# Multi-layer transformer forward pass over 512 tokens of width 1024

A Trainium2 kernel in Tile, and a series of changes to it. Each change is traced through the code, then its result is given.

The kernel keeps the residual stream in four tiles h[0] to h[3] of 128 tokens each and a transposed copy, split into a high and a low F32R part, in CA (and later CB). Weights arrive by DMA through unit, where ScalarE makes the high part wh and VectorE the low part wl, and mm3 adds three products per block into a PSUM tile of tag mm. Two layers run mixer1 followed by ffn1 with layer norm; the later blocks use RMS norm, mixer_a, mixer_b, ffn2 and ple. Small steps that need not run at once, such as the gain multiply of layer_norm, wait as closures in the list later until run_later. Tile derives all semaphores from the order of reads and writes in the code and gives each tile its slot at its first write.

## The inputs

The reference program's inputs, by name, type and shape:

~~~text
x: float32 [1, 512, 1024]
w_in: float32 [2, 1024, 2594]
cmp_pos: float32 [2, 2, 32, 64]
cmp_w1: float32 [2, 2, 2048, 64]
cmp_w2: float32 [2, 2, 64, 64]
gla_w_gate2: float32 [2, 16, 192]
gla_b_gate: float32 [2, 192]
gla_norm_g: float32 [2, 384]
pool_w: float32 [2, 4, 64, 64]
pool_scale: float32 [2, 256]
w_out: float32 [2, 1024, 1024]
ln1_g: float32 [2, 1024]
ln1_b: float32 [2, 1024]
w_up: float32 [2, 1024, 4096]
w_down: float32 [2, 4096, 1024]
ln2_g: float32 [2, 1024]
ln2_b: float32 [2, 1024]
p_2: float32 [2, 1, 512, 256]
norm_g_2: float32 [2, 8, 1024]
ffn_wi_2: float32 [2, 2, 1024, 5632]
ffn_wo_2: float32 [2, 2, 2816, 1024]
ple_proj_2: float32 [2, 256, 1024]
ple_gate_2: float32 [2, 1024, 1024]
a_wqkv_2: float32 [1, 1024, 4608]
a_wo_2: float32 [1, 512, 1024]
b_wqkv_2: float32 [1, 1024, 1536]
b_wo_2: float32 [1, 1024, 1024]
b_sink_2: float32 [1, 16]
c_wqkv_2: float32 [0, 1024, 3072]
c_wo_2: float32 [0, 1024, 1024]
c_rpb_2: float32 [0, 16, 15, 31]
~~~

## The kernel

This version passes the check below. Parts that the changes do not touch are left out, as marked.

~~~python
from contextlib import ExitStack
import numpy as np
import concourse.bacc as _bacc
import concourse.bass as bass
import concourse.tile as _tile
from concourse import mybir
from concourse._compat import with_exitstack
from concourse.bass_utils import run_bass_kernel_spmd
F32 = mybir.dt.float32
F32R = mybir.dt.float32r
BF16 = mybir.dt.bfloat16
I32 = mybir.dt.int32
AF = mybir.ActivationFunctionType
OP = mybir.AluOpType
AX = mybir.AxisListType
PSUM = bass.MemoryType.PSUM
S, D = 512, 1024
NT = S // 128
KT = D // 128
ALPHA = 4 ** 0.25
NEG = -1e30
FF1, FF2 = 4096, 2816
P_IN = 2594
GLA0 = 1170
POOL_W = (2, 4, 8, 16)
RAW, WHL = 3, 4
XRAW, XWHL = 3, 2
RS1 = 1 + 3.2e-7
HP = 300
HPA = 100
OMM, SMM = 0, 0
HT, HF, HN = 1, 1, 5
AF_ = (0, 1, 4, 5)
AR = (0, 1, 2, 3)
HPB = 300
POPS = (1, 1, 2, 2)
POPB = 2
# ... lines 38 to 41 left out
    def rope(tok):
        ang = (tok.astype(f)[:, :, None] * inv).astype(f).astype(np.float64)
        c, s = np.cos(ang).astype(f), np.sin(ang).astype(f)
        return np.concatenate([c, c], -1), np.concatenate([-s, s], -1)
# ... lines 46 to 80 left out
def dap(x, off, dims):
    return bass.AP(tensor=x.tensor, offset=x.offset + off, ap=[list(d) for d in dims])
@with_exitstack
def tile_kernel(ctx: ExitStack, tc, a, out, stop=None):
    nc = tc.nc
    pe, act, dve, pool_e, sp = nc.tensor, nc.scalar, nc.vector, nc.gpsimd, nc.sync
    def mk(es, name, bufs, space=None):
        kw = {"space": space} if space else {}
        return es.enter_context(tc.tile_pool(name=name, bufs=bufs, **kw))
# ... lines 90 to 93 left out
    def open_extra():
        es = ExitStack()
        extra.extend((mk(es, "xraw", XRAW), mk(es, "xwhl", XWHL)))
        es.callback(extra.clear)
        return es
# ... lines 99 to 107 left out
    cst = cp.tile([128, 384], F32, name="cst")
# ... lines 109 to 115 left out
    def axt(name="ax", pool=None):
        if pool is None:
            turn[0] += 1
            pool = (ax, sx)[turn[0] % 2]
        return pool.tile([128, 512], F32, tag="ax", name=name)
    def mmt(name="mm"):
        return mm.tile([128, 512], F32, tag="mm", name=name)
    def split(h, l, src):
        act.copy(h, src)
        dve.tensor_tensor(l, src, h, OP.subtract)
    def unit(srcs, shape, gk=None):
        n = int(np.prod(shape[1:]))
        turn[1] += 1
        rp, wp = raw_p, w_p
        if extra:
            rp = extra[0] if turn[1] % (RAW + XRAW) < XRAW else raw_p
            wp = extra[1] if turn[1] % (WHL + XWHL) < XWHL else w_p
        raw = rp.tile([128, 1024], F32, tag="raw", name="raw")
        v = raw[:, :2 * n]
        if len(shape) == 3:
            d = v.rearrange("p (a b c) -> p a b c", a=2, b=shape[1])
            for i, src in enumerate(srcs):
                sp.dma_start(d[:, i], src)
        else:
            sp.dma_start(v.rearrange("p (a b) -> p a b", a=2), srcs)
        wh = wp.tile([128, 1024], F32R, tag="wh", name="wh")[:, :2 * n]
        wl = wp.tile([128, 1024], F32R, tag="wl", name="wl")[:, :2 * n]
        with ExitStack() as es:
            if hold:
                for ins in hold.pop(0):
                    es.enter_context(tc.issue_after(ins))
            if gk is None:
                split(wh, wl, v)
            else:
                for i in range(2):
                    sl = slice(i * n, i * n + n)
                    gv = gT[:, gk[1] + i, gk[0]:gk[0] + 1]
                    act.activation(wh[:, sl], v[:, sl], AF.Copy, scale=gv)
                    dve.scalar_tensor_tensor(wl[:, sl], v[:, sl], gv, wh[:, sl], op0=OP.mult, op1=OP.subtract)
        return (wh.rearrange("p (a b) -> p a b", a=2), wl.rearrange("p (a b) -> p a b", a=2))
    def mm3(ps, sh, sl, mh, ml, start, stop):
        pe.matmul(ps, sh, mh, start=start, stop=False)
        pe.matmul(ps, sl, mh, start=False, stop=False)
        pe.matmul(ps, sh, ml, start=False, stop=stop)
    def rsqrt(src, n, mul, eps):
        x = s_p.tile([128, n], F32, tag="rsx", name="rsx")
        dve.tensor_scalar(x, src, mul, eps, op0=OP.mult, op1=OP.add)
        return rsqrt_of(x, n)
    def rsqrt_of(x, n, post=1.0):
        y, b, xa, xb = (s_p.tile([128, n], F32, tag="rs" + i, name="rs" + i) for i in "ybpq")
# ... lines 166 to 169 left out
        for xi, c2, c1, f in steps:
            if n == 1:
                dve.scalar_tensor_tensor(b, y, xi[:, 0:1], y, op0=OP.mult, op1=OP.mult)
            else:
                dve.tensor_tensor(b, y, y, OP.mult)
                dve.tensor_tensor(b, b, xi, OP.mult)
            mark["dve"] = dve.scalar_tensor_tensor(y, b, c1 * f, y, op0=OP.add, op1=OP.mult)
        return y
    def bcast_row(row_ap, n, tag="g"):
        t = g_p.tile([128, n], F32, tag=tag, name=tag)
        sp.dma_start(t, dap(row_ap, 0, [[0, 128], [1, n]]))
        return t
    gT = cp.tile([128, KT, 24], F32, name="gT")
    def load_gains():
        grow = t_p.tile([24, D], F32, tag="t4", name="grow")
        sp.dma_start(grow[0:16, :], a["norm_g_2"].rearrange("l n d -> (l n) d"))
        for i, nm in enumerate(("ln1_g", "ln1_b", "ln2_g", "ln2_b")):
            sp.dma_start(grow[16 + 2 * i:18 + 2 * i, :], a[nm])
        def turned():
            gps = axt()
            for k in range(KT):
                pe.transpose(gps[:, k * 24:(k + 1) * 24], grow[:, k * 128:(k + 1) * 128], ident[:24, :24])
            dve.tensor_copy(gT.rearrange("p k n -> p (k n)"), gps[:, :KT * 24])
        later.append(turned)
    def load_mask(dst, c0):
        for c in range(0, dst.shape[1], 512):
            n = min(512, dst.shape[1] - c)
            v = t_p.tile([128, 512], F32, tag="gv", name="mskf")[:, :n]
            sp.dma_start(v, a["c_msk"][:, c0 + c:c0 + c + n])
            dve.tensor_copy(dst[:, c:c + n], v)
    def xT_tiles(p):
        return (p.tile([128, KT, S], F32R, tag="xh", name="xh"),
                p.tile([128, KT, S], F32R, tag="xl", name="xl"))
    def part_T(src, t, xT, k0, n):
        ps = axt().rearrange("p (j c) -> p j c", j=4)[:, :n]
        for j in range(n):
            pe.transpose(ps[:, j, :], src[:, j * 128:(j + 1) * 128], ident)
        split(xT[0][:, k0:k0 + n, t * 128:(t + 1) * 128], xT[1][:, k0:k0 + n, t * 128:(t + 1) * 128], ps)
    def to_T(src, t, xT, gi=None, bi=None):
        for q in range(2):
            ps = axt().rearrange("p (j c) -> p j c", j=4)
            for j in range(4):
                k = q * 4 + j
                pe.transpose(ps[:, j, :], src[:, k * 128:(k + 1) * 128], ident)
            v = ps
            if gi is not None:
                v = t_p.tile([128, 4, 128], F32, tag="gv", name="gv")
                for j in range(4):
                    k = q * 4 + j
                    bias = 0.0 if bi is None else gT[:, k, bi:bi + 1]
                    act.activation(v[:, j, :], ps[:, j, :], AF.Identity, bias=bias,
                                   scale=gT[:, k, gi:gi + 1])
            split(xT[0][:, q * 4:q * 4 + 4, t * 128:(t + 1) * 128],
                  xT[1][:, q * 4:q * 4 + 4, t * 128:(t + 1) * 128], v)
    def nat_tok(x, k, t):
        return x[:, k, t * 128:(t + 1) * 128]
    def perm_tok(x, k, t):
        return x[:, k, t:S:4]
    def gemm_T(xT, wsrc, shape, cons, sel=nat_tok, nk=KT, gi=None, pre=None):
        n = int(np.prod(shape[1:]))
        pss = [mm.tile([128, 512], F32, tag="mm", name="mm") for _ in range(NT)]
        for ku in range(nk // 2):
            wh, wl = unit(wsrc(ku), shape, None if gi is None else (gi, 2 * ku))
            for t in range(NT):
                if pre and ku == 0:
                    pre(t)
                for j in range(2):
                    k = ku * 2 + j
                    mm3(pss[t][:, :n], sel(xT[0], k, t), sel(xT[1], k, t), wh[:, j], wl[:, j],
                        k == 0, k == nk - 1)
        for t in range(NT):
            cons(t, pss[t][:, :n])
    def gemm_steps(xT, wsrc, shape, cons, gi=None):
        n = int(np.prod(shape[1:]))
        us, pss = {}, {}
        def step(hf, ku):
            if ku == 0:
                for t in (2 * hf, 2 * hf + 1):
                    pss[t] = mmt()
            if hf == 0:
                us[ku] = unit(wsrc(ku), shape, None if gi is None else (gi, 2 * ku))
# ... lines 251 to 258 left out
        return [lambda hf=hf, ku=ku: step(hf, ku) for hf in range(2) for ku in range(KT // 2)]
    def cols(w, c0, n, ld):
        return lambda ku: dap(w, ku * 256 * ld + c0, [[ld, 128], [128 * ld, 2], [1, n]])
    def down_group(*args, **kw):
        for step in down_steps(*args, **kw):
            step()
    def down_steps(hid, w, row0, first, last, init, done, gi=None, us=None):
        us = {} if us is None else us
        def get(cc, u):
            r = row0 + u * 256
            if (cc, r) not in us:
                us[cc, r] = unit(dap(w, r * D + cc * 512, [[D, 128], [128 * D, 2], [1, 512]]), (2, 512),
                                 None if gi is None else (gi, r // 128))
            return us[cc, r]
        order = [(t, cc) for t in range(NT) for cc in range(2)] if last else \
                [(t, cc) for cc in range(2) for t in range(NT)]
        def step(t, cc):
            ps = mm.tile([128, 512], F32, tag="mm", name="mm")
            for f, (hh, hl) in enumerate(hid):
                wh, wl = get(cc, f // 2)
                mm3(ps, hh[:, t * 128:(t + 1) * 128], hl[:, t * 128:(t + 1) * 128],
                    wh[:, f % 2], wl[:, f % 2], f == 0, f == len(hid) - 1)
            sl = slice(cc * 512, cc * 512 + 512)
            if first:
                init(t, cc, sl, ps)
            else:
                dve.tensor_tensor(acc[t][:, sl], acc[t][:, sl], ps, OP.add)
            if last and cc == 1:
                done(t)
        return [lambda t=t, cc=cc: step(t, cc) for t, cc in order]
    def tiles(C, k0, k1):
        return [(C[0][:, k, :], C[1][:, k, :]) for k in range(k0, k1)]
    acc = [None] * NT
    h = [None] * NT
    def new_acc(t):
        acc[t] = a_p.tile([128, D], F32, tag="acc", name="acc")
    def init_res(t, cc, sl, ps):
        if cc == 0:
            new_acc(t)
        dve.scalar_tensor_tensor(acc[t][:, sl], h[t][:, sl], ALPHA, ps, op0=OP.mult, op1=OP.add)
    def init_copy(t, cc, sl, ps):
        if cc == 0:
            new_acc(t)
        act.copy(acc[t][:, sl], ps)
    def layer_norm(t, xT, gi, bi, g_b, b_b):
        st = s_p.tile([128, 12], F32, tag="bn", name="bn")
        mv = s_p.tile([128, 2], F32, tag="mv", name="mv")
        for q in range(2):
            dve.bn_stats(st[:, q * 6:q * 6 + 6], acc[t][:, q * 512:(q + 1) * 512])
        dve.bn_aggr(mv, st)
        if xT is None:
            dve.scalar_tensor_tensor(h[t], acc[t], mv[:, 0:1], g_b, op0=OP.subtract, op1=OP.mult)
            r = rsqrt(mv[:, 1:2], 1, 1.0, 1e-5)
            dve.scalar_tensor_tensor(h[t], h[t], r, b_b, op0=OP.mult, op1=OP.add)
            return
        r = rsqrt(mv[:, 1:2], 1, 1.0, 1e-5)
        dve.tensor_scalar(h[t], acc[t], mv[:, 0:1], r, op0=OP.subtract, op1=OP.mult)
        to_T(h[t], t, xT, gi, bi)
        def rest():
            dve.tensor_tensor(h[t], h[t], g_b, OP.mult)
            dve.tensor_tensor(h[t], h[t], b_b, OP.add)
        later.append(rest)
    later = []
    def run_later():
        for f in later:
            f()
        later.clear()
    def rms(src, post=1.0):
        ss = s_p.tile([128, 2], F32, tag="ss", name="ss")
        for q in range(2):
            scr = t_p.tile([128, 512], BF16, tag="gv", name="scr")
            act.activation(scr, src[:, q * 512:(q + 1) * 512], AF.Square, scale=D ** -0.5, accum_out=ss[:, q:q + 1])
        x = s_p.tile([128, 1], F32, tag="rsx", name="rsx")
        dve.scalar_tensor_tensor(x, ss[:, 0:1], 1e-6, ss[:, 1:2], op0=OP.add, op1=OP.add)
        return rsqrt_of(x, 1, post)
    def rms_T(t, xT):
        r = rms(h[t])
        xn = acc[t]
        for q in range(2):
            mark["act"] = act.activation(xn[:, q * 512:(q + 1) * 512], h[t][:, q * 512:(q + 1) * 512], AF.Copy,
                                         scale=r)
        if t == HT:
            hold[:] = [()] * HF + [(mark["dve"].ins, mark["act"].ins)] * HN
        to_T(xn, t, xT)
    def rms_add(t, y, g_b, post):
        yg = t_p.tile([128, D], F32, tag="t4", name="yg")
        r = rms(y, post)
        for q in range(2):
            sl = slice(q * 512, q * 512 + 512)
            dve.tensor_tensor(yg[:, sl], y[:, sl], g_b[:, sl], OP.mult)
        for q in range(2):
            sl = slice(q * 512, q * 512 + 512)
            dve.scalar_tensor_tensor(h[t][:, sl], yg[:, sl], r, h[t][:, sl], op0=OP.mult, op1=OP.add)
    def finish():
        for t in range(NT):
            sp.dma_start(out[t * 128:(t + 1) * 128, :], h[t])
    def hid_slot(C, s, f):
        return C[0][:, s * 4 + f, :], C[1][:, s * 4 + f, :]
    def ffn1(l, xT, C, tmp_p, done):
        w = a["w_up"][l]
        def up(g, halves):
            pss = [mm.tile([128, 512], F32, tag="mm", name="mm") for _ in range(4)]
            us = [None] * 4
            for hf in range(halves):
                n = S // halves
                ts = slice(hf * n, hf * n + n)
                for ku in range(4):
                    if hf == 0:
                        us[ku] = unit(dap(w, ku * 256 * FF1 + g * 512,
                                          [[FF1, 128], [128 * FF1, 2], [1, 512]]), (2, 512))
                    wh, wl = us[ku]
                    for f in range(4):
                        fs_ = slice(f * 128, f * 128 + 128)
                        for j in range(2):
                            k = ku * 2 + j
                            xh, xl = xT[0][:, k, ts], xT[1][:, k, ts]
                            o = pss[f][:, ts]
                            pe.matmul(o, wh[:, j, fs_], xh, start=k == 0, stop=False)
                            pe.matmul(o, wh[:, j, fs_], xl, start=False, stop=False)
                            pe.matmul(o, wl[:, j, fs_], xh, start=False, stop=k == 7)
            hid = []
            for f in range(4):
                rl = tmp_p.tile([128, S], F32, tag="rl", name="rl")
                act.activation(rl, pss[f], AF.Relu)
                dve.tensor_tensor(rl, rl, rl, OP.mult)
                hh, hl = hid_slot(C, g % 2, f)
                split(hh, hl, rl)
                hid.append((hh, hl))
            return hid
        def dn(g, hid):
            down_group(hid, a["w_down"][l], g * 512, g == 0, g == G - 1, init_res, done)
        G = FF1 // 512
# ... lines 391 to 398 left out
    def ffn2(l, e, xT, C, tmp_p, done, gi):
        w = a["ffn_wi_2"][l, e]
        ld = 2 * FF2
        def up(c, halves, g, f0):
            pss = [mm.tile([128, 512], F32, tag="mm", name="mm") for _ in range(4)]
            us = [None] * 4
            for hf in range(halves):
                n = S // halves
                ts = slice(hf * n, hf * n + n)
                for ku in range(4):
                    if hf == 0:
                        us[ku] = unit([dap(w, (ku * 256 + i * 128) * ld + c * 256,
                                           [[ld, 128], [FF2, 2], [1, 256]]) for i in range(2)], (2, 2, 256), (gi, 2 * ku))
                    wh, wl = us[ku]
                    for i, c0 in enumerate((0, 256, 128, 384)):
                        fs_ = slice(c0, c0 + 128)
                        for j in range(2):
                            k = ku * 2 + j
                            xh, xl = xT[0][:, k, ts], xT[1][:, k, ts]
                            o = pss[i][:, ts]
                            pe.matmul(o, wh[:, j, fs_], xh, start=k == 0, stop=False)
                            pe.matmul(o, wh[:, j, fs_], xl, start=False, stop=False)
                            pe.matmul(o, wl[:, j, fs_], xh, start=False, stop=k == 7)
            hid = []
            for f in range(2):
                sg = tmp_p.tile([128, S], F32, tag="rl", name="rl")
                act.activation(sg, pss[2 * f], AF.Silu)
                dve.tensor_tensor(sg, sg, pss[2 * f + 1], OP.mult)
                hh, hl = hid_slot(C, g % 2, f0 + f)
                split(hh, hl, sg)
                hid.append((hh, hl))
            return hid
        groups = [[0], [1, 2], [3, 4], [5, 6], [7, 8], [9, 10]]
        def dn(g, hid):
            down_group(hid, a["ffn_wo_2"][l, e], groups[g][0] * 256, g == 0, g == len(groups) - 1,
                       init_copy, done)
# ... lines 435 to 443 left out
    def rope(x, tab, t, nh, p):
        c, s = tab
        t1 = p.tile([128, 12, 16], F32, tag="rp1", name="rp1")[:, :nh]
        t2 = p.tile([128, 12, 16], F32, tag="rp2", name="rp2")[:, :nh]
        cb = c[:, t:t + 1, :].to_broadcast([128, nh, 16])
        sb = s[:, t:t + 1, :]
        dve.tensor_tensor(t1, x[:, :, 0:16], cb, OP.mult)
        dve.tensor_tensor(t2[:, :, 0:8], x[:, :, 8:16], sb[:, :, 0:8].to_broadcast([128, nh, 8]), OP.mult)
        dve.tensor_tensor(t2[:, :, 8:16], x[:, :, 0:8], sb[:, :, 8:16].to_broadcast([128, nh, 8]), OP.mult)
        dve.tensor_tensor(x[:, :, 0:16], t1, t2, OP.add)
    def headT(src):
        ps = axt()
        for t in range(NT):
            pe.transpose(ps[:64, t * 128:(t + 1) * 128], src(t), ident)
        return ps[:64]
    def stack_q(p, src, q=None, **kw):
        ps = headT(src)
        if q is None:
            q = p.tile([128, S], F32R, **kw)
        act.copy(q[0:64], ps)
        dve.tensor_tensor(q[64:128], ps, q[0:64], OP.subtract)
        return q
    def stack_k(p, src, nm, **kw):
        ps = headT(src)
        kh = p.tile([128, S], F32R, name=nm + "h", **{k: v + "h" for k, v in kw.items()})
        kl = p.tile([128, S], F32R, name=nm + "l", **{k: v + "l" for k, v in kw.items()})
        for x in (0, 64):
            act.copy(kh[x:x + 64], ps)
            dve.tensor_tensor(kl[x:x + 64], ps, kh[0:64], OP.subtract)
        return kh, kl
    def scores(ps, q, k, qs, ks):
        pe.matmul(ps, q[:, qs], k[0][:, ks], start=True, stop=False)
        pe.matmul(ps, q[:, qs], k[1][:, ks], start=False, stop=True)
    def softmax_pt(s_list, m, p_p, sc=0.125, tpool=None, width=512):
        nm = s_p.tile([128, 1], F32, tag="nm", name="nm")
        dve.tensor_scalar(nm, m, -sc, None, op0=OP.mult)
        blocks = []
        for i, s in enumerate(s_list):
            n = s.shape[-1]
            pr = p_p.tile([128, width], F32, tag="P", name="P")[:, :n]
            act.activation(pr, s, AF.Exp, bias=nm, scale=sc)
            tp = axt("tp", tpool)
            for b in range(n // 128):
                pe.transpose(tp[:, b * 128:(b + 1) * 128], pr[:, b * 128:(b + 1) * 128], ident)
            pt = p_p.tile([128, width], F32, tag="PT", name="PT")[:, :n]
            (act.copy if i % 2 == 0 else dve.tensor_copy)(pt, tp[:, :n])
            blocks += [pt[:, b * 128:(b + 1) * 128] for b in range(n // 128)]
        return blocks, nm
    def mixer1(l, xT, done, pre):
        ms = ExitStack()
        mp = mk(ms, "mx", 1)
        w = a["w_in"][l]
        for t in range(NT):
            new_acc(t)
        mixed = list(acc)
        gs = ExitStack()
        gp = mk(gs, "gla", 1)
        gt = mk(gs, "glt", 2)
        nq = mp.tile([128, NT, 6, 64], F32, name="nq")
        nk0 = mp.tile([128, NT, 384], F32, name="nk0")
        nkw = mp.tile([128, NT, 128], F32, name="nkw")
        gat = mp.tile([128, NT, 18], F32, name="gat")
        v65 = mp.tile([128, NT, 2, 2, 65], F32, name="v65")
        msk = mp.tile([128, 512], BF16, name="msk")
        G = gp.tile([128, NT, 1424], F32, name="G")
        def up(c0, n, pre=None):
            gemm_T(xT, cols(w, GLA0 + c0, n, P_IN), (2, n), lambda t, ps: act.copy(G[:, t, c0:c0 + n], ps), pre=pre)
            run_later()
        up(0, 512, pre)
        if l == 0:
            load_gains()
        load_mask(msk, 0)
        cg = gp.tile([128, 452], F32, name="cg")
        sp.dma_start(cg, a["c_gla"][:, 0:452])
        pb = []
        for e in range(2):
            x = t_p.tile([128, D], F32, tag="t4", name="pb")[:, :576]
            sp.dma_start(x, a["c_gla"][:, 580 + 576 * e:1156 + 576 * e])
            pb.append(x.rearrange("p (g c) -> p g c", g=4))
        cmpm = mp.tile([128, NT, 32], F32, name="cmpm")
        sp.dma_start(cmpm.rearrange("p t n -> p (t n)"), a["c_gla"][:, 452:580])
        tri, blk, ind = cg[:, 0:128], cg[:, 128:256], cg[:, 256:258]
        bd = cg[:96, 260:452]
        gmk = tri.bitcast(I32)
        w2b = gp.tile([17, 192], F32, name="w2b")
        sp.dma_start(w2b[0:16, :], a["gla_w_gate2"][l])
        sp.dma_start(w2b[16:17, :], a["gla_b_gate"][l:l + 1])
        wpl = gp.tile([128, 2, 128], F32, name="wpl")
        pool_e.memset(wpl, 0.0)
        for y in range(2):
            sp.dma_start(wpl[y * 64:y * 64 + 64, :, y * 64:y * 64 + 64],
                         a["pool_w"][l].rearrange("(x y) c d -> y c x d", y=2)[y])
        gb = g_p.tile([128, D], F32, tag="g", name="gb")
        ng, psc = gb[:, 0:384], gb[:, 384:640]
        sp.dma_start(ng, dap(a["gla_norm_g"], l * 384, [[0, 128], [1, 384]]))
        sp.dma_start(psc, dap(a["pool_scale"], l * 256, [[0, 128], [1, 256]]))
        up(512, 512)
        up(1024, 400)
        gq, gk, gv = G[:, :, 0:192], G[:, :, 192:384], G[:, :, 384:768]
        glr, gog, pu = G[:, :, 768:784], G[:, :, 784:1168], G[:, :, 1168:1424]
        for gp2 in range(2):
            pp = axt()
            for y in range(2):
                g = gp2 * 2 + y
                for j in range(NT):
                    n = min(144, S - 128 * j)
                    pe.matmul(pp[y * 64:y * 64 + 64, j * 128:j * 128 + n], pu[:, j, g * 64:(g + 1) * 64],
                              pb[min(j, 1)][:, g, :n], start=j == 0, stop=True,
                              skip_group_check=True)
            pT = t_p.tile([128, 4, 128], F32, tag="gv", name="pT").rearrange("p a b -> p (a b)")
            act.copy(pT, pp)
            for t in range(NT):
                yp = axt()
# ... lines 557 to 562 left out
        lrT = t_p.tile([128, D], F32, tag="t4", name="lrT")[:17, :S]
        pool_e.memset(lrT, 1.0)
        act.copy(lrT[0:16, :], tp[:16, :])
        gkk = gp.tile([128, NT, 192], F32, name="gkk")
        mn = gp.tile([128, NT, 192], F32, name="mn")
# ... lines 568 to 577 left out
        ke = gp.tile([128, NT, 192], F32, name="ke")
# ... lines 579 to 592 left out
        dec = gp.tile([96, NT, 2, 2], F32, name="dec")
# ... lines 594 to 600 left out
        qdT = gp.tile([96, 2, S], F32, name="qdT")
# ... lines 602 to 612 left out
        aTs = [gp.tile([128, 3, 128], F32, name=f"aT{i}") for i in range(3)]
# ... lines 614 to 616 left out
        osq = gp.tile([128, NT, 6], F32, name="osq")
        for t in range(NT):
# ... lines 619 to 636 left out
            for c in range(2):
# ... lines 638 to 649 left out
                dsm = t_p.tile([128, 2, 256], F32, tag="gv", name="dsm")[:96, :, :192]
# ... lines 651 to 653 left out
                else:
                    ns = gt.tile([96, 2, 192], F32, tag="st", name="st")
# ... lines 656 to 659 left out
            sq = t_p.tile([128, D], F32, tag="t4", name="osq2")[:, :384]
# ... lines 661 to 668 left out
        def c_q(t, ps):
            act.copy(nq[:, t].rearrange("p h d -> p (h d)"), ps)
            rope(nq[:, t], rope_nat, t, 6, mp)
        def c_k0(t, ps):
            act.copy(nk0[:, t], ps)
            rope(nk0[:, t, 0:128].rearrange("p (g d) -> p g d", g=2), rope_nat, t, 2, mp)
            rope(nk0[:, t, 256:384].rearrange("p (g d) -> p g d", g=2), rope_nat, t, 2, mp)
        def c_v(t, ps):
            act.copy(nkw[:, t], ps[:, 128:256])
            rope(nkw[:, t].rearrange("p (g d) -> p g d", g=2), rope_nat, t, 2, mp)
            act.copy(v65[:, t, 0, :, 0:64], ps[:, 0:128].rearrange("p (g d) -> p g d", g=2))
            act.copy(v65[:, t, 1, :, 0:64], ps[:, 256:384].rearrange("p (g d) -> p g d", g=2))
            act.copy(gat[:, t], ps[:, 384:402])
# ... lines 682 to 691 left out
        for v in range(2):
            x = t_p.tile([128, D], F32, tag="t4", name="w1").rearrange("p (i c) -> p i c", i=16)
            sp.dma_start(x, a["cmp_w1"][l, v].rearrange("(i p) c -> p i c", p=128))
            w1.append(x)
        w2 = npl.tile([64, 2, 64], F32, name="w2")
        sp.dma_start(w2, a["cmp_w2"][l].rearrange("v p c -> p v c"))
        cpos = npl.tile([64, 2, 64], F32, name="cpos")
# ... lines 699 to 702 left out
        posT = npl.tile([128, 2, 16], F32, name="posT")
# ... lines 704 to 707 left out
        for v in range(2):
            k2 = g_p.tile([128, D], F32, tag="g", name="k2").rearrange("p (g c) -> p g c", g=2)
# ... lines 710 to 721 left out
            pc = npl.tile([64, 1], F32, name=f"pc{v}")
            dve.tensor_copy(pc, hp[:64, 62:63])
            x = npl.tile([64, 2, 32], F32, name=f"gx{v}")
            th = npl.tile([64, 2, 32], F32, name=f"gt{v}")
# ... lines 726 to 736 left out
        kch = npl.tile([128, 64], F32R, name="kch")
        kcl = npl.tile([128, 64], F32R, name="kcl")
        w2d = npl.tile([64, 2, 64], F32, name="w2d")
# ... lines 740 to 744 left out
        vcb = npl.tile([96, 2, 3, 65], F32, name="vcb")
        pool_e.memset(vcb, 0.0)
        vrep = npl.tile([64, 2, 3, 32], F32, name="vrep")
# ... lines 748 to 750 left out
        for g in range(2):
            pe.matmul(vcp[:96, g * 64:(g + 1) * 64], vrep[:, g].rearrange("p x n -> p (x n)"), w2[:, 1],
                      start=True, stop=True)
        for x in range(3):
            r = slice(32 * x, 32 * x + 32)
            act.copy(vcb[r, :, x, 0:64], vcp[r, 0:128].rearrange("p (g d) -> p g d", g=2))
            pool_e.memset(vcb[r, :, x, 64:65], 1.0)
        def kst(b, x, o):
            return [stack_k(npl, lambda t, g=g: x[:, t, o + g * 64:o + g * 64 + 64], f"k{b}{g}") for g in range(2)]
        qT = [stack_q(npl, lambda t, g=g, x=x: nq[:, t, g * 3 + x], name=f"q{g}{x}") for g in range(2) for x in range(3)]
        kT = [kst(0, nk0, 256)]
        def gate(t, br):
            return gat[:, t].rearrange("p (h b) -> p h b", b=3)[:, :, br]
        def combine(t, br, op):
            ov = op[:, :390].rearrange("p (h d) -> p h d", h=6)
            dn = s_p.tile([128, 6], F32, tag="dn", name="dn")
            dve.tensor_scalar(dn, ov[:, :, 64], 1e-30, None, op0=OP.max)
            dve.reciprocal(dn, dn)
            if br:
                dve.tensor_tensor(dn, dn, gate(t, br), OP.mult)
            fb = dn[:, :, None].to_broadcast([128, 6, 64])
            mo = om[:, t].rearrange("p (h d) -> p h d", h=6)
            if br == 0:
                dve.tensor_tensor(mo, ov[:, :, 0:64], fb, OP.mult)
            else:
                tm = p2_.tile([128, 6, 64], F32, tag="cmb", name="cmb")
                dve.tensor_tensor(tm, ov[:, :, 0:64], fb, OP.mult)
                dve.tensor_tensor(mo, mo, tm, OP.add)
        for u in range(2):
# ... lines 780 to 786 left out
            sc = t_p.tile([128, D], F32, tag="t4", name="sc")[:, :384].rearrange("p (h n) -> p h n", n=32)
# ... lines 788 to 791 left out
            mx = s_p.tile([128, 12], F32, tag="mx6", name="mx6")
# ... lines 793 to 800 left out
            pc = t_p.tile([128, 4, 128], F32, tag="gv", name="pcT")[:96]
# ... lines 802 to 822 left out
        for t in range(NT):
            tsl = slice(t * 128, (t + 1) * 128)
            nb = t + 1
            for br in range(2):
                with tc.high_priority(offset=HP):
                    op = mmt("o")
                    nh = (3, 2, 1, 1)[t]
                    for h0 in range(0, 6, nh):
                        n = nb * 128
                        sps = axt("s", sx)
                        m = s_p.tile([128, nh], F32, tag="m", name="m")
# ... lines 834 to 837 left out
                        nm = s_p.tile([128, nh], F32, tag="nm", name="nm")
                        dve.tensor_scalar(nm, m, -0.125, None, op0=OP.mult)
                        pr = pp_.tile([128, 512], F32, tag="P", name="P")
# ... lines 841 to 846 left out
                        pt = pp_.tile([128, 512], F32, tag="PT", name="PT")
# ... lines 848 to 864 left out
    def mixer_a(xT, gi, done):
# ... lines 866 to 870 left out
        v65 = mp.tile([128, 3, NT, 8, 65], F32, name="av65")
        for g in range(3):
            pool_e.memset(v65[:, g, :, :, 64:65], 1.0)
        msk = mp.tile([128, 772], BF16, name="amsk")
# ... lines 875 to 877 left out
        ob = list(acc)
        def init_same(t, cc, sl, ps):
            act.copy(acc[t][:, sl], ps)
        def mix_T(x, src):
            ps = axt()
            for r_ in range(NT):
                pe.transpose(ps[:, r_ * 128:(r_ + 1) * 128], src(r_), ident)
            split(xT[0][:, x, :].rearrange("p (s r) -> p r s", r=4), xT[1][:, x, :].rearrange("p (s r) -> p r s", r=4),
                  ps.rearrange("p (r s) -> p r s", r=4))
        def c_kg0(t, ps):
            k = ob[t][:, 512:1024]
            act.copy(k, ps)
            rope(k.rearrange("p (h d) -> p h d", h=8), rope_nat, t, 8, mp)
# ... lines 891 to 895 left out
        for hp in range(4):
            q3 = mp.tile([128, NT, 3, 128], F32, tag="q3", name="q3")
            k2 = mp.tile([128, NT, 2, 128], F32, tag="k2", name="k2")
            def c_q3(t, ps, q3=q3):
                act.copy(q3[:, t], ps.rearrange("p (g c) -> p g c", g=3))
                rope(q3[:, t].rearrange("p g (h d) -> p (g h) d", h=2), rope_perm, t, 6, mp)
            def c_k2(t, ps, k2=k2):
                act.copy(k2[:, t], ps.rearrange("p (g c) -> p g c", g=2))
                rope(k2[:, t].rearrange("p g (h d) -> p (g h) d", h=2), rope_perm, t, 4, mp)
            def seg(c0, ng):
                return lambda ku: [dap(w, (ku * 256 + i * 128) * ld + c0, [[ld, 128], [512, ng], [1, 128]])
                                   for i in range(2)]
            gemm_T(xT, seg(hp * 128, 3), (2, 3, 128), c_q3, sel=perm_tok, gi=gi)
            gemm_T(xT, seg(2048 + hp * 128, 2), (2, 2, 128), c_k2, sel=perm_tok, gi=gi)
            def T4(src):
                ps = axt()
                for t in range(NT):
                    pe.transpose(ps[:, t * 128:(t + 1) * 128], src(t), ident)
                return ps
            def plain(ps, nm, e):
                x = mp.tile([128, S], F32, tag=nm, name=nm)
                e(x, ps)
                return x
            q0 = [stack_q(ap_, lambda t, x=x: q3[:, t, 0, x * 64:x * 64 + 64], tag="aq", name="aq") for x in range(2)]
            k0 = [stack_k(ap_, lambda t, x=x: ob[t][:, 512 + hp * 128 + x * 64:576 + hp * 128 + x * 64], "ak", tag="ak")
                  for x in range(2)]
            qg = [plain(T4(lambda t, g=g: q3[:, t, g]), f"qg{g}", act.copy) for g in (1, 2)]
            kg = [plain(T4(lambda t, g=g: k2[:, t, g]), f"kg{g}", dve.tensor_copy) for g in (0, 1)]
            alone = hp == 3
            if alone:
                ol = mp.tile([128, NT, 128], F32, name="ol")
                for x in range(3):
                    mix_T(x, lambda r_, x=x: ob[r_][:, x * 128:(x + 1) * 128])
                wo, us = a["a_wo_2"][0], {}
                fill = down_steps(tiles(xT, 0, 2), wo, 0, True, False, init_same, None, us=us)
                fill = [fill[i] for i in AF_]
            for r_ in range(NT):
                if alone:
                    if fill and r_ in AR:
                        fill.pop(0)()
                with tc.high_priority(offset=HPA):
                    tsl = slice(r_ * 128, r_ * 128 + 128)
                    op = mmt("o") if alone and OMM else axt("o", ax)
                    for x in range(2):
# ... lines 940 to 947 left out
                        m0 = s_p.tile([128, 1], F32, tag="m0", name="m0")
                        m = s_p.tile([128, 1], F32, tag="m", name="m")
# ... lines 950 to 955 left out
                    dn = s_p.tile([128, 2], F32, tag="dn", name="dn")
# ... lines 957 to 967 left out
    def mixer_b(xT, gi, C, done):
# ... lines 969 to 974 left out
        v65 = mp.tile([128, NT, 4, 65], F32, name="bv65")
        pool_e.memset(v65[:, :, :, 64:65], 1.0)
        msk = mp.tile([128, 384], BF16, name="bmsk")
        load_mask(msk, 512)
        snk = mp.tile([128, 16], F32, name="snk")
        sp.dma_start(snk, dap(a["b_sink_2"], 0, [[0, 128], [1, 16]]))
        snk8 = mp.tile([128, 16], F32, name="snk8")
        dve.tensor_scalar(snk8, snk, 8.0, None, op0=OP.mult)
        kk = t_p.tile([128, D], F32, tag="t4", name="bk").rearrange("p (t c) -> p t c", t=NT)
        def c_kv(t, ps):
            act.copy(kk[:, t], ps[:, 0:256])
            act.copy(v65[:, t, :, 0:64], ps[:, 256:512].rearrange("p (h d) -> p h d", h=4))
            rope(kk[:, t].rearrange("p (h d) -> p h d", h=4), rope_nat, t, 4, mp)
        gemm_T(xT, cols(w, 1024, 512, ld), (2, 512), c_kv, gi=gi)
        qs = [mp.tile([128, NT, 2, 4, 64], F32, name=f"bq{kp}") for kp in range(2)]
        def c_q(t, ps, qq):
            act.copy(qq[:, t].rearrange("p y x d -> p (y x d)"), ps)
            rope(qq[:, t].rearrange("p y x d -> p (y x) d"), rope_nat, t, 8, mp)
        gemm_T(xT, cols(w, 0, 512, ld), (2, 512), lambda t, ps: c_q(t, ps, qs[0]), gi=gi)
        fill = gemm_steps(xT, cols(w, 512, 512, ld), (2, 512), lambda t, ps: c_q(t, ps, qs[1]), gi=gi)
        for kp in range(2):
            qq = qs[kp]
            with tc.high_priority(offset=HPB):
                kT = [stack_k(bk, lambda t, y=y: kk[:, t, (2 * kp + y) * 64:(2 * kp + y) * 64 + 64], "bk", tag="bk")
                      for y in range(2)]
                qT = [[stack_q(None, lambda t, y=y, x=x: qq[:, t, y, x], C[y][:, kp * 4 + x, :]) for y in range(2)]
                      for x in range(4)]
            for i in range(16):
                if True:
                    x, t = (i // 4, i % 4) if kp == 0 else (i % 4, i // 4)
                    with tc.high_priority(offset=HPB):
                        tsl = slice(t * 128, (t + 1) * 128)
                        j0, j1 = max(0, t - 1), min(NT - 1, t + 1)
                        nb = j1 - j0 + 1
                        mo = 128 * (j0 - t + 1)
                        op = mmt("o")
                        es = s_p.tile([128, 2], F32, tag="es", name="es")
                        for y in range(2):
                            hd = (2 * kp + y) * 4 + x
                            sps = axt("s", sx)[:, :nb * 128]
                            ks = slice(j0 * 128, (j1 + 1) * 128)
                            scores(sps, qT[x][y], kT[y], tsl, ks)
                            m = s_p.tile([128, 1], F32, tag="m", name="m")
# ... lines 1018 to 1025 left out
                        dn = s_p.tile([128, 2], F32, tag="dn", name="dn")
# ... lines 1027 to 1033 left out
                    if i % 2:
                        for _ in range(1 if kp == 0 else POPB):
                            if fill:
                                fill.pop(0)()
            if kp == 0:
                for t in range(NT):
                    part_T(qq[:, t].rearrange("p y x d -> p (y x d)"), t, C, 0, 4)
                fill = down_steps(tiles(C, 0, 4), a["b_wo_2"][0], 0, True, False, init_copy, None)
                last = down_steps(tiles(C, 4, KT), a["b_wo_2"][0], 512, False, True, None, done)
        for f in fill + last:
            f()
        ms.close()
    def ple(l, cur, nxt):
        ps_ = ExitStack()
        ep = mk(ps_, "ple", 1)
        pt = t_p.tile([128, D], F32, tag="t4", name="pt").rearrange("p (t c) -> p t c", t=NT)
        sp.dma_start(pt, a["p_2"][l, 0].rearrange("(t p) c -> p t c", p=128))
        pT = (ep.tile([128, 2, S], F32R, name="pTh"), ep.tile([128, 2, S], F32R, name="pTl"))
        for k in range(2):
            ps = axt()
            for t in range(NT):
                pe.transpose(ps[:, t * 128:(t + 1) * 128], pt[:, t, k * 128:(k + 1) * 128], ident)
            split(pT[0][:, k, :], pT[1][:, k, :], ps)
        g_b = bcast_row(a["norm_g_2"][l, 7], D)
        eu = []
        w = a["ple_gate_2"][l]
        down_group(tiles(cur, 0, 4), w, 0, True, False, init_copy, None, 8 * l + 6)
        gate = down_steps(tiles(cur, 4, KT), w, 512, False, True, None, lambda t: None, 8 * l + 6)
        for i, f in enumerate(gate):
            t, cc = divmod(i, 2)
            if len(eu) <= cc:
                eu.append(unit(cols(a["ple_proj_2"][l], cc * 512, 512, D)(0), (2, 512)))
            wh, wl = eu[cc]
            ps = mmt()
            for k in range(2):
                mm3(ps, nat_tok(pT[0], k, t), nat_tok(pT[1], k, t), wh[:, k], wl[:, k], k == 0, k == 1)
            f()
            y = acc[t][:, cc * 512:cc * 512 + 512]
            act.activation(y, y, AF.Sigmoid)
            dve.tensor_tensor(y, y, ps, OP.mult)
            if cc == 1:
                rms_add(t, acc[t], g_b, 1.0)
                if nxt is not None:
                    rms_T(t, nxt)
                else:
                    for q in range(2):
                        sl = slice(q * 512, q * 512 + 512)
                        sp.dma_start(out[t * 128:(t + 1) * 128, sl], h[t][:, sl])
        ps_.close()
    CA = xT_tiles(x_p)
    for t in range(NT):
        h[t] = h_p.tile([128, D], F32, tag="h", name="h")
        if t == 0:
            sp.dma_start(h[t], a["x"][0, t * 128:(t + 1) * 128, :])
    def first(t):
        if t == 0:
            for u in range(1, NT):
                sp.dma_start(h[u], a["x"][0, u * 128:(u + 1) * 128, :])
        to_T(h[t], t, CA)
    def open_C():
        cs, es = ExitStack(), ExitStack()
        C = xT_tiles(mk(cs, "xT2", 1))
        es.enter_context(open_extra())
        return cs, es, C, mk(es, "ftmp", 2)
    for l in range(2):
        gbs = []
        def done0(t):
            if not gbs:
                gbs.extend((bcast_row(a["ln1_g"][l], D), bcast_row(a["ln1_b"][l], D)))
            layer_norm(t, CA, 16 + l, 18 + l, *gbs)
        mixer1(l, CA, done0, None if l else first)
        cs, es, CB, ft = open_C()
        g_b2, b_b2 = bcast_row(a["ln2_g"][l], D), bcast_row(a["ln2_b"][l], D)
        def done(t):
            layer_norm(t, CA if l == 0 else None, 20 + l, 22 + l, g_b2, b_b2)
            if l == 1:
                rms_T(t, CA)
        ffn1(l, CA, CB, ft, done)
        if l == 0:
            es.close()
            cs.close()
        if stop == f"ffn{l}":
            run_later()
            if l:
                es.close()
# ... lines 1119 to 1121 left out
    def done01(t):
        rms_add(t, acc[t], g_b1, 0.5)
        rms_T(t, CA)
# ... lines 1125 to 1130 left out
    def done02(t):
        rms_add(t, acc[t], g_b3, 1.0)
        rms_T(t, CA)
# ... lines 1134 to 1136 left out
    def done03(t):
        rms_add(t, acc[t], g_b5, 0.5)
        rms_T(t, CA)
# ... lines 1140 to 1142 left out
    def done11(t):
        rms_add(t, acc[t], g_b11, 0.5)
        rms_T(t, CB)
# ... lines 1146 to 1151 left out
    def done12(t):
        rms_add(t, acc[t], g_b13, 1.0)
        rms_T(t, CB)
# ... lines 1155 to 1159 left out
    def done13(t):
        rms_add(t, acc[t], g_b15, 0.5)
        rms_T(t, CB)
# ... lines 1163 to 1166 left out
_NAMES = ("x", "w_in", "cmp_pos", "cmp_w1", "cmp_w2", "gla_w_gate2", "gla_b_gate", "gla_norm_g", "pool_w",
# ... lines 1168 to 1170 left out
def kernel(x, w_in, cmp_pos, cmp_w1, cmp_w2, gla_w_gate2, gla_b_gate, gla_norm_g, pool_w, pool_scale,
# ... lines 1172 to 1178 left out
    aps = {n: nc.dram_tensor(n, v.shape, mybir.dt.from_np(v.dtype), kind="ExternalInput").ap()
           for n, v in ins.items()}
    o = nc.dram_tensor("out_0_dram", (1, S, D), F32, kind="ExternalOutput").ap()
# ... lines 1182 to 1188 left out
~~~

## The check

Each version is built for the chip and then run in the instruction-level simulator with its race detector on. The run must end, and the outputs must be finite and agree with the reference within bounds. A version can fail by a data race (a PSUM bank conflict among them), a semaphore race, a deadlock, NaN or inf, wrong values, a read of memory that it has not written, or a refusal by the build. The simulator fills memory that was never written with NaN and refuses most reads of bytes that still belong to an earlier tile. Tile gives a tile its slot at its first write; tiles of one tag take their slots in the order in which the code first writes them, while other ready work may be reordered; a deadlock over slots is found when the kernel is built.

## Change 1, to the kernel above

~~~diff
--- before.py
+++ after.py
@@ -179,18 +179,15 @@
         t = g_p.tile([128, n], F32, tag=tag, name=tag)
         sp.dma_start(t, dap(row_ap, 0, [[0, 128], [1, n]]))
         return t
+    grow = t_p.tile([24, D], F32, tag="t4", name="grow")
+    sp.dma_start(grow[0:16, :], a["norm_g_2"].rearrange("l n d -> (l n) d"))
+    for i, nm in enumerate(("ln1_g", "ln1_b", "ln2_g", "ln2_b")):
+        sp.dma_start(grow[16 + 2 * i:18 + 2 * i, :], a[nm])
+    gps = axt()
+    for k in range(KT):
+        pe.transpose(gps[:, k * 24:(k + 1) * 24], grow[:, k * 128:(k + 1) * 128], ident[:24, :24])
     gT = cp.tile([128, KT, 24], F32, name="gT")
-    def load_gains():
-        grow = t_p.tile([24, D], F32, tag="t4", name="grow")
-        sp.dma_start(grow[0:16, :], a["norm_g_2"].rearrange("l n d -> (l n) d"))
-        for i, nm in enumerate(("ln1_g", "ln1_b", "ln2_g", "ln2_b")):
-            sp.dma_start(grow[16 + 2 * i:18 + 2 * i, :], a[nm])
-        def turned():
-            gps = axt()
-            for k in range(KT):
-                pe.transpose(gps[:, k * 24:(k + 1) * 24], grow[:, k * 128:(k + 1) * 128], ident[:24, :24])
-            dve.tensor_copy(gT.rearrange("p k n -> p (k n)"), gps[:, :KT * 24])
-        later.append(turned)
+    dve.tensor_copy(gT.rearrange("p k n -> p (k n)"), gps[:, :KT * 24])
     def load_mask(dst, c0):
         for c in range(0, dst.shape[1], 512):
             n = min(512, dst.shape[1] - c)
@@ -225,14 +222,12 @@
         return x[:, k, t * 128:(t + 1) * 128]
     def perm_tok(x, k, t):
         return x[:, k, t:S:4]
-    def gemm_T(xT, wsrc, shape, cons, sel=nat_tok, nk=KT, gi=None, pre=None):
+    def gemm_T(xT, wsrc, shape, cons, sel=nat_tok, nk=KT, gi=None):
         n = int(np.prod(shape[1:]))
         pss = [mm.tile([128, 512], F32, tag="mm", name="mm") for _ in range(NT)]
         for ku in range(nk // 2):
             wh, wl = unit(wsrc(ku), shape, None if gi is None else (gi, 2 * ku))
             for t in range(NT):
-                if pre and ku == 0:
-                    pre(t)
                 for j in range(2):
                     k = ku * 2 + j
                     mm3(pss[t][:, :n], sel(xT[0], k, t), sel(xT[1], k, t), wh[:, j], wl[:, j],
@@ -343,9 +338,7 @@
     def rms_add(t, y, g_b, post):
         yg = t_p.tile([128, D], F32, tag="t4", name="yg")
         r = rms(y, post)
-        for q in range(2):
-            sl = slice(q * 512, q * 512 + 512)
-            dve.tensor_tensor(yg[:, sl], y[:, sl], g_b[:, sl], OP.mult)
+        dve.tensor_tensor(yg, y, g_b, OP.mult)
         for q in range(2):
             sl = slice(q * 512, q * 512 + 512)
             dve.scalar_tensor_tensor(h[t][:, sl], yg[:, sl], r, h[t][:, sl], op0=OP.mult, op1=OP.add)
@@ -489,7 +482,7 @@
             (act.copy if i % 2 == 0 else dve.tensor_copy)(pt, tp[:, :n])
             blocks += [pt[:, b * 128:(b + 1) * 128] for b in range(n // 128)]
         return blocks, nm
-    def mixer1(l, xT, done, pre):
+    def mixer1(l, xT, done):
         ms = ExitStack()
         mp = mk(ms, "mx", 1)
         w = a["w_in"][l]
@@ -505,13 +498,6 @@
         gat = mp.tile([128, NT, 18], F32, name="gat")
         v65 = mp.tile([128, NT, 2, 2, 65], F32, name="v65")
         msk = mp.tile([128, 512], BF16, name="msk")
-        G = gp.tile([128, NT, 1424], F32, name="G")
-        def up(c0, n, pre=None):
-            gemm_T(xT, cols(w, GLA0 + c0, n, P_IN), (2, n), lambda t, ps: act.copy(G[:, t, c0:c0 + n], ps), pre=pre)
-            run_later()
-        up(0, 512, pre)
-        if l == 0:
-            load_gains()
         load_mask(msk, 0)
         cg = gp.tile([128, 452], F32, name="cg")
         sp.dma_start(cg, a["c_gla"][:, 0:452])
@@ -537,8 +523,11 @@
         ng, psc = gb[:, 0:384], gb[:, 384:640]
         sp.dma_start(ng, dap(a["gla_norm_g"], l * 384, [[0, 128], [1, 384]]))
         sp.dma_start(psc, dap(a["pool_scale"], l * 256, [[0, 128], [1, 256]]))
-        up(512, 512)
-        up(1024, 400)
+        G = gp.tile([128, NT, 1424], F32, name="G")
+        for c0, n in ((0, 512), (512, 512), (1024, 400)):
+            gemm_T(xT, cols(w, GLA0 + c0, n, P_IN), (2, n),
+                   lambda t, ps, c0=c0, n=n: act.copy(G[:, t, c0:c0 + n], ps))
+            run_later()
         gq, gk, gv = G[:, :, 0:192], G[:, :, 192:384], G[:, :, 384:768]
         glr, gog, pu = G[:, :, 768:784], G[:, :, 784:1168], G[:, :, 1168:1424]
         for gp2 in range(2):
@@ -1083,12 +1072,8 @@
     CA = xT_tiles(x_p)
     for t in range(NT):
         h[t] = h_p.tile([128, D], F32, tag="h", name="h")
-        if t == 0:
-            sp.dma_start(h[t], a["x"][0, t * 128:(t + 1) * 128, :])
-    def first(t):
-        if t == 0:
-            for u in range(1, NT):
-                sp.dma_start(h[u], a["x"][0, u * 128:(u + 1) * 128, :])
+        sp.dma_start(h[t], a["x"][0, t * 128:(t + 1) * 128, :])
+    for t in range(NT):
         to_T(h[t], t, CA)
     def open_C():
         cs, es = ExitStack(), ExitStack()
@@ -1101,7 +1086,7 @@
             if not gbs:
                 gbs.extend((bcast_row(a["ln1_g"][l], D), bcast_row(a["ln1_b"][l], D)))
             layer_norm(t, CA, 16 + l, 18 + l, *gbs)
-        mixer1(l, CA, done0, None if l else first)
+        mixer1(l, CA, done0)
         cs, es, CB, ft = open_C()
         g_b2, b_b2 = bcast_row(a["ln2_g"][l], D), bcast_row(a["ln2_b"][l], D)
         def done(t):
~~~

The change loads and transposes the gains into gT during setup, loads and transposes all of h before mixer1, moves the first G GEMM behind the constant loads, and makes one multiply in rms_add. Two things are to be checked: whether gb can get its g_p slot while the closures in later still need earlier gain rows, and whether ident is written before the transposes of grow read it.

The closure `rest` of layer_norm reads h[t], g_b and b_b; for layer 0's ffn1 the rows are g_b2 and b_b2. In mixer1 for l = 1, the loads of ng and psc, which first write gb, now stand ahead of the G loop's first `run_later()`. Everything `rest` reads was written earlier, it takes no new tile, and it does not touch gb. It is ready work that may be placed ahead of the gb loads, so the rows are released and no circle closes. For l = 0 the list later is empty there.

The grow block runs in the body of tile_kernel, below the constants that begin at `cst = cp.tile([128, 384], F32, name="cst")`, and uses ident, whose definition is not printed and is taken to stand in that setup. Tile holds each transpose for ident and for the five DMAs that fill 16 + 4 × 2 = 24 rows. Eight transposes write 192 columns of gps, exactly those copied to gT.

Four to_T calls fill eight k slices each before mixer1, so CA is complete. The single multiply covers the same 1024 columns.

Verdict: it passes the check.

Result: the version passed the check.

## Change 2, to the kernel above

~~~diff
--- before.py
+++ after.py
@@ -231,8 +231,6 @@
         for ku in range(nk // 2):
             wh, wl = unit(wsrc(ku), shape, None if gi is None else (gi, 2 * ku))
             for t in range(NT):
-                if pre and ku == 0:
-                    pre(t)
                 for j in range(2):
                     k = ku * 2 + j
                     mm3(pss[t][:, :n], sel(xT[0], k, t), sel(xT[1], k, t), wh[:, j], wl[:, j],
~~~

The change removes from gemm_T the two lines that call pre(t) before each token tile's matmuls in the first weight unit, and leaves the pre parameter and its callers in place. Two things are to be checked: whether every part of CA is written before the first gemm_T of mixer1 reads it, and whether h[1] to h[3] are loaded from x before init_res reads them.

For layer 0, `mixer1(l, CA, done0, None if l else first)` passes first through up to gemm_T as pre, and first is what runs `to_T(h[t], t, CA)`. With the two lines gone, gemm_T accepts pre and never calls it. In the first unit, at t = 0 and k = 0, mm3 issues `pe.matmul(ps, sh, mh, start=start, stop=False)`, where sh is nat_tok(CA[0], 0, 0), that is xh[:, 0, 0:128]. The split has written wh, but xh has no writer ahead of this matmul, so Tile has no edge on which to hold it. The layer_norm in done0 writes CA only at the end of this mixer. The matmul reads unwritten bytes of xh.

The setup loop loads h[0] alone, and the loads of h[1] to h[3] sit in first under `if t == 0:`, so they are lost too. init_res adds h[t] to a projection of the mixer's own results, which come after the GEMM, so xh is met first. A chip would multiply leftover bytes and produce a wrong G.

Verdict: it reads memory that it has not written, or goes out of bounds.

Result: the version read memory that it had not written, or went out of bounds.

~~~text
RuntimeError: Attempt to read data for sbuf tensor xh_94 (id: 8) accessed memory that's uninitialized
~~~

## Change 3, to the kernel above

~~~diff
--- before.py
+++ after.py
@@ -343,9 +343,7 @@
     def rms_add(t, y, g_b, post):
         yg = t_p.tile([128, D], F32, tag="t4", name="yg")
         r = rms(y, post)
-        for q in range(2):
-            sl = slice(q * 512, q * 512 + 512)
-            dve.tensor_tensor(yg[:, sl], y[:, sl], g_b[:, sl], OP.mult)
+        dve.tensor_tensor(yg, y, g_b, OP.mult)
         for q in range(2):
             sl = slice(q * 512, q * 512 + 512)
             dve.scalar_tensor_tensor(h[t][:, sl], yg[:, sl], r, h[t][:, sl], op0=OP.mult, op1=OP.add)
@@ -454,23 +452,29 @@
     def headT(src):
         ps = axt()
         for t in range(NT):
-            pe.transpose(ps[:64, t * 128:(t + 1) * 128], src(t), ident)
-        return ps[:64]
-    def stack_q(p, src, q=None, **kw):
+            pe.transpose(ps[:, t * 128:(t + 1) * 128], src(t), ident)
+        return ps
+    def stack_q(src, tile):
         ps = headT(src)
-        if q is None:
-            q = p.tile([128, S], F32R, **kw)
-        act.copy(q[0:64], ps)
-        dve.tensor_tensor(q[64:128], ps, q[0:64], OP.subtract)
-        return q
-    def stack_k(p, src, nm, **kw):
+        qs = []
+        for x in range(2):
+            q = tile(x)
+            a, b = slice(64 * x, 64 * x + 64), slice(64 - 64 * x, 128 - 64 * x)
+            act.copy(q[a], ps[a])
+            dve.tensor_tensor(q[b], ps[a], q[a], OP.subtract)
+            qs.append(q)
+        return qs
+    def stack_k(src, tile):
         ps = headT(src)
-        kh = p.tile([128, S], F32R, name=nm + "h", **{k: v + "h" for k, v in kw.items()})
-        kl = p.tile([128, S], F32R, name=nm + "l", **{k: v + "l" for k, v in kw.items()})
-        for x in (0, 64):
-            act.copy(kh[x:x + 64], ps)
-            dve.tensor_tensor(kl[x:x + 64], ps, kh[0:64], OP.subtract)
-        return kh, kl
+        ks = []
+        for x in range(2):
+            kh, kl = tile(x, "h"), tile(x, "l")
+            a = slice(64 * x, 64 * x + 64)
+            for y in (0, 64):
+                act.copy(kh[y:y + 64], ps[a])
+                dve.tensor_tensor(kl[y:y + 64], ps[a], kh[a], OP.subtract)
+            ks.append((kh, kl))
+        return ks
     def scores(ps, q, k, qs, ks):
         pe.matmul(ps, q[:, qs], k[0][:, ks], start=True, stop=False)
         pe.matmul(ps, q[:, qs], k[1][:, ks], start=False, stop=True)
@@ -756,8 +760,12 @@
             act.copy(vcb[r, :, x, 0:64], vcp[r, 0:128].rearrange("p (g d) -> p g d", g=2))
             pool_e.memset(vcb[r, :, x, 64:65], 1.0)
         def kst(b, x, o):
-            return [stack_k(npl, lambda t, g=g: x[:, t, o + g * 64:o + g * 64 + 64], f"k{b}{g}") for g in range(2)]
-        qT = [stack_q(npl, lambda t, g=g, x=x: nq[:, t, g * 3 + x], name=f"q{g}{x}") for g in range(2) for x in range(3)]
+            return stack_k(lambda t: x[:, t, o:o + 128],
+                           lambda g, part: npl.tile([128, S], F32R, name=f"k{b}{g}{part}"))
+        qT = []
+        for i in range(0, 6, 2):
+            qT += stack_q(lambda t: nq[:, t, i:i + 2].rearrange("p h d -> p (h d)"),
+                          lambda x: npl.tile([128, S], F32R, name=f"q{i + x}"))
         kT = [kst(0, nk0, 256)]
         def gate(t, br):
             return gat[:, t].rearrange("p (h b) -> p h b", b=3)[:, :, br]
@@ -916,9 +924,9 @@
                 x = mp.tile([128, S], F32, tag=nm, name=nm)
                 e(x, ps)
                 return x
-            q0 = [stack_q(ap_, lambda t, x=x: q3[:, t, 0, x * 64:x * 64 + 64], tag="aq", name="aq") for x in range(2)]
-            k0 = [stack_k(ap_, lambda t, x=x: ob[t][:, 512 + hp * 128 + x * 64:576 + hp * 128 + x * 64], "ak", tag="ak")
-                  for x in range(2)]
+            q0 = stack_q(lambda t: q3[:, t, 0], lambda x: ap_.tile([128, S], F32R, tag="aq", name="aq"))
+            k0 = stack_k(lambda t: ob[t][:, 512 + hp * 128:640 + hp * 128],
+                         lambda x, part: ap_.tile([128, S], F32R, tag="ak" + part, name="ak"))
             qg = [plain(T4(lambda t, g=g: q3[:, t, g]), f"qg{g}", act.copy) for g in (1, 2)]
             kg = [plain(T4(lambda t, g=g: k2[:, t, g]), f"kg{g}", dve.tensor_copy) for g in (0, 1)]
             alone = hp == 3
@@ -995,10 +1003,15 @@
         for kp in range(2):
             qq = qs[kp]
             with tc.high_priority(offset=HPB):
-                kT = [stack_k(bk, lambda t, y=y: kk[:, t, (2 * kp + y) * 64:(2 * kp + y) * 64 + 64], "bk", tag="bk")
-                      for y in range(2)]
-                qT = [[stack_q(None, lambda t, y=y, x=x: qq[:, t, y, x], C[y][:, kp * 4 + x, :]) for y in range(2)]
-                      for x in range(4)]
+                kT = stack_k(lambda t: kk[:, t, kp * 128:kp * 128 + 128],
+                             lambda x, part: bk.tile([128, S], F32R, tag="bk" + part, name="bk"))
+                qT = [[None, None] for _ in range(4)]
+                for x in (0, 2):
+                    for y in range(2):
+                        for z, q in enumerate(stack_q(
+                                lambda t: qq[:, t, y, x:x + 2].rearrange("p x d -> p (x d)"),
+                                lambda z: C[y][:, kp * 4 + x + z, :])):
+                            qT[x + z][y] = q
             for i in range(16):
                 if True:
                     x, t = (i // 4, i % 4) if kp == 0 else (i % 4, i // 4)
~~~

The change transposes two heads at a time in headT, has stack_q and stack_k build both heads' tiles from one PSUM tile, and merges rms_add's two multiplies. Two things are to be checked: whether every reader of the second stack_q tile accepts its high part in rows 64 to 127, and whether kh[a] is written before each subtraction in stack_k reads it.

stack_q now puts the second head's high part in rows 64 to 127 and its remainder in rows 0 to 63. The reader scores contracts over all 128 rows against k[0] and then k[1], and stack_k is meant to hold one head's part in both halves of each. High and low therefore meet the same key rows in either position, and each q[a] is copied before the subtraction reads it. This place holds.

In stack_k the loop is `for y in (0, 64):` while a is 64 to 127 for x = 1. At y = 0 `act.copy(kh[y:y + 64], ps[a])` writes rows 0 to 63, and then `dve.tensor_tensor(kl[y:y + 64], ps[a], kh[a], OP.subtract)` reads rows 64 to 127. Those rows are written only at y = 64, which Tile orders after this read. The first such call is `kst(0, nk0, 256)` with g = 1, tile k01h. Its upper rows still hold bytes of earlier tiles, so the read is refused. A chip would subtract those leftovers and spoil rows 0 to 63 of kl.

Verdict: it reads memory that it has not written, or goes out of bounds.

Result: the version read memory that it had not written, or went out of bounds.

~~~text
RuntimeError: Attempt to read data for sbuf tensor k01h_1512 (id: 193) accessed memory that's potentially conflicting with
  - G_120 (line 512, id: 24)
  - cg_317 (line 520, id: 39)
~~~

## Change 4, on top of change 1

~~~diff
--- before.py
+++ after.py
@@ -1032,6 +1032,11 @@
         for f in fill + last:
             f()
         ms.close()
+    def out_proj(mixT, w, nk, init, done, gi=None):
+        hid = [(mixT[0][:, k, :], mixT[1][:, k, :]) for k in range(nk)]
+        step = 4 if nk > 4 else 2
+        for k0 in range(0, nk, step):
+            down_group(hid[k0:k0 + step], w, k0 * 128, k0 == 0, k0 + step >= nk, init, done, gi)
     def ple(l, cur, nxt):
         ps_ = ExitStack()
         ep = mk(ps_, "ple", 1)
@@ -1045,30 +1050,28 @@
             split(pT[0][:, k, :], pT[1][:, k, :], ps)
         g_b = bcast_row(a["norm_g_2"][l, 7], D)
         eu = []
-        w = a["ple_gate_2"][l]
-        down_group(tiles(cur, 0, 4), w, 0, True, False, init_copy, None, 8 * l + 6)
-        gate = down_steps(tiles(cur, 4, KT), w, 512, False, True, None, lambda t: None, 8 * l + 6)
-        for i, f in enumerate(gate):
-            t, cc = divmod(i, 2)
-            if len(eu) <= cc:
-                eu.append(unit(cols(a["ple_proj_2"][l], cc * 512, 512, D)(0), (2, 512)))
-            wh, wl = eu[cc]
-            ps = mmt()
-            for k in range(2):
-                mm3(ps, nat_tok(pT[0], k, t), nat_tok(pT[1], k, t), wh[:, k], wl[:, k], k == 0, k == 1)
-            f()
-            y = acc[t][:, cc * 512:cc * 512 + 512]
-            act.activation(y, y, AF.Sigmoid)
-            dve.tensor_tensor(y, y, ps, OP.mult)
-            if cc == 1:
-                rms_add(t, acc[t], g_b, 1.0)
-                if nxt is not None:
-                    rms_T(t, nxt)
-                else:
-                    for q in range(2):
-                        sl = slice(q * 512, q * 512 + 512)
-                        sp.dma_start(out[t * 128:(t + 1) * 128, sl], h[t][:, sl])
+        def done(t):
+            act.activation(acc[t], acc[t], AF.Sigmoid)
+            for cc in range(2):
+                if len(eu) <= cc:
+                    eu.append(unit(cols(a["ple_proj_2"][l], cc * 512, 512, D)(0), (2, 512)))
+                wh, wl = eu[cc]
+                ps = mmt()
+                for k in range(2):
+                    mm3(ps, nat_tok(pT[0], k, t), nat_tok(pT[1], k, t), wh[:, k], wl[:, k], k == 0, k == 1)
+                sl = slice(cc * 512, cc * 512 + 512)
+                dve.tensor_tensor(acc[t][:, sl], acc[t][:, sl], ps, OP.mult)
+            rms_add(t, acc[t], g_b, 1.0)
+            if nxt is not None:
+                rms_T(t, nxt)
+            else:
+                sp.dma_start(out[t * 128:(t + 1) * 128, :], h[t])
+        out_proj(cur, a["ple_gate_2"][l], KT, init_copy, done, 8 * l + 6)
         ps_.close()
+    def mixed_T(mixed, C):
+        for t in range(NT):
+            to_T(mixed[t], t, C)
+        return C
     CA = xT_tiles(x_p)
     for t in range(NT):
         h[t] = h_p.tile([128, D], F32, tag="h", name="h")
~~~

The change routes ple's gate projection through a new out_proj, moves the sigmoid, the ple_proj_2 matmuls and the residual step into a done callback, and adds an unused mixed_T. Two things are to be checked: whether the wh and wl slots suffice for the eu units beside the gate units held in us, and whether both halves of acc[t] hold their full sums before the sigmoid.

In out_proj's second down_group, t runs outside cc and us keeps the keys (0, 512), (0, 768), (1, 512), (1, 768): four units read through t = 3. done(0) adds two in eu, directly after step(0, 0) and step(0, 1) made the four. That is six live wh and six wl from six consecutive turns; where extra is open, the modulus WHL + XWHL = 6 gives two to xwhl and four to w_p. The passing version it starts from needs the same six: tiles of tag mm are first written in code order, its t = 0 products use all six, and t = 3 reads them again. The slots therefore suffice, and after done(0) ple makes no further unit.

The first down_group writes both halves of every acc[t] through init_copy from k tiles 0 to 3. The second adds k tiles 4 to 7 for cc = 0, then cc = 1, and `if last and cc == 1:` calls done(t) after that add. The sigmoid reads all 1024 columns, so Tile makes it wait for both adds, and the multiplies by ps follow it.

Verdict: it passes the check.

Result: the version passed the check.

## Change 5, on top of change 4

~~~diff
--- before.py
+++ after.py
@@ -1075,8 +1075,12 @@
     CA = xT_tiles(x_p)
     for t in range(NT):
         h[t] = h_p.tile([128, D], F32, tag="h", name="h")
-        sp.dma_start(h[t], a["x"][0, t * 128:(t + 1) * 128, :])
-    for t in range(NT):
+        if t == 0:
+            sp.dma_start(h[t], a["x"][0, t * 128:(t + 1) * 128, :])
+    def first(t):
+        if t == 0:
+            for u in range(1, NT):
+                sp.dma_start(h[u], a["x"][0, u * 128:(u + 1) * 128, :])
         to_T(h[t], t, CA)
     def open_C():
         cs, es = ExitStack(), ExitStack()
~~~

The change loads only h[0] in the setup loop and places the loads of h[1] to h[3] and the to_T calls that fill CA inside a function first(t). Two things are to be checked: whether h[1] to h[3] are loaded before init_res reads them, and whether first runs for every t before gemm_T in mixer1 reads CA.

The setup loop now issues one load, of h[0]. The loads of h[1] to h[3] stand in first under `if t == 0:`, and they are issued only if first is called. init_res reads h[t] together with the sums of a projection, and those sums come from matmuls that follow mixer1's GEMMs. A missing load would be met there, after the G GEMM.

From the definition of first to the G GEMM, the code is open_C, done0, `mixer1(l, CA, done0)` and the constant loads in mixer1. In the version it starts from, mixer1 and gemm_T take no hook, so first is defined and not called on this path. Its `to_T(h[t], t, CA)` was CA's only writer before the mixer; done0's layer_norm writes CA at the mixer's end. In the first unit, at t = 0 and k = 0, mm3 passes nat_tok(CA[0], 0, 0), xh[:, 0, 0:128], as the stationary operand. wh is written, xh is not, and Tile has no writer to wait for, so the matmul reads unwritten memory of xh. The unloaded h[1] to h[3] are a second fault that is reached later. A chip would compute G from leftover bytes.

Verdict: it reads memory that it has not written, or goes out of bounds.

Result: the version read memory that it had not written, or went out of bounds.

~~~text
RuntimeError: Attempt to read data for sbuf tensor xh_110 (id: 9) accessed memory that's uninitialized
~~~
